# Stick-breaking phase: next pair's q/k projections moved to the pair boundary, with the ScalarE evacuation and weight-split order changed to match

A Trainium2 kernel in raw Bass, reviewed for correctness before it was run.

## The reference

~~~python
import jax, jax.numpy as jnp
from jax import lax
import numpy as np
D_MODEL = 1024
BATCH = 1
SEQ = 1024
DEPTH = 1
CHUNK = 64
HEAD_DIM = 64
RWKV_HEADS = 8
D_RWKV = RWKV_HEADS * HEAD_DIM
SB_HEADS = 8
D_SB = SB_HEADS * HEAD_DIM
DECAY_LORA = 64
AAA_LORA = 64
GATE_LORA = 128
D_FF = 4 * D_MODEL
Q_BLOCK = 128
DEEPNORM_ALPHA = (2.0 * DEPTH) ** 0.25
DEEPNORM_BETA = (8.0 * DEPTH) ** -0.25
LN_EPS = 1e-5
ADALN_EPS = 1e-6
GN_EPS = 64e-5
RW_SIZES = (D_RWKV, D_RWKV, D_RWKV, DECAY_LORA, AAA_LORA, GATE_LORA)
REST_SIZES = (D_SB, D_SB, D_SB, D_MODEL, D_MODEL)
D_SHIFT = sum(RW_SIZES)
D_IN = D_SHIFT + sum(REST_SIZES)
kernel_name = 'rwkv7_stickbreaking_hybrid_deepnorm_adaln'
def _split(t, sizes):
    return jnp.split(t, np.cumsum(sizes)[:-1].tolist(), axis=-1)
def _layernorm(x, g, b):
    x32 = x.astype(jnp.float32)
    mu = jnp.mean(x32, axis=-1, keepdims=True)
    var = jnp.mean(jnp.square(x32 - mu), axis=-1, keepdims=True)
    return (x32 - mu) * lax.rsqrt(var + LN_EPS) * g + b
def _modulate(x, shift, scale):
    x32 = x.astype(jnp.float32)
    mu = jnp.mean(x32, axis=-1, keepdims=True)
    var = jnp.mean(jnp.square(x32 - mu), axis=-1, keepdims=True)
    return (x32 - mu) * lax.rsqrt(var + ADALN_EPS) * (1.0 + scale) + shift
def _rwkv7_scan(r, w, k, v, a, b):
    def step(state, inp):
        r_t, w_t, k_t, v_t, a_t, b_t = inp
        sa = jnp.einsum('bhvk,bhk->bhv', state, a_t)
        state = (state * w_t[:, :, None, :] + sa[..., None] * b_t[:, :, None, :]
                 + v_t[..., None] * k_t[:, :, None, :])
        return state, jnp.einsum('bhvk,bhk->bhv', state, r_t)
    bsz, _, nh, n = r.shape
    xs = tuple(jnp.moveaxis(t, 1, 0) for t in (r, w, k, v, a, b))
    _, y = lax.scan(step, jnp.zeros((bsz, nh, n, n), jnp.float32), xs)
    return jnp.moveaxis(y, 0, 1)
def _stick_breaking(q, k, v):
    bsz, s_len, nh, d = q.shape
    nb = s_len // Q_BLOCK
    scale = d ** -0.5
    qh = q.astype(jnp.float32).transpose(0, 2, 1, 3)
    kh = k.astype(jnp.float32).transpose(0, 2, 1, 3)
    vh = v.astype(jnp.float32).transpose(0, 2, 1, 3)
    qb = qh.reshape(bsz, nh, nb, Q_BLOCK, d).transpose(2, 0, 1, 3, 4)
    key_pos = jnp.arange(s_len)
    def block(args):
        q_blk, i = args
        q_pos = i * Q_BLOCK + jnp.arange(Q_BLOCK)
        mask = key_pos[None, :] < q_pos[:, None]
        z = jnp.einsum('bhqd,bhkd->bhqk', q_blk, kh) * scale
        log_beta = jax.nn.log_sigmoid(z)
        log_1m = jnp.where(mask, jax.nn.log_sigmoid(-z), 0.0)
        between = lax.cumsum(log_1m, axis=3, reverse=True) - log_1m
        att = jnp.where(mask, jnp.exp(log_beta + between), 0.0)
        return jnp.einsum('bhqk,bhkd->bhqd', att, vh)
    o = lax.map(block, (qb, jnp.arange(nb)))
    return o.transpose(1, 0, 3, 2, 4).reshape(bsz, s_len, nh * d)
def _group_norm(y, g, b):
    mu = jnp.mean(y, axis=-1, keepdims=True)
    var = jnp.mean(jnp.square(y - mu), axis=-1, keepdims=True)
    return (y - mu) * lax.rsqrt(var + GN_EPS) * g.reshape(RWKV_HEADS, HEAD_DIM) + b.reshape(RWKV_HEADS, HEAD_DIM)
def _time_mix(h, w_in, mu_shift, rw_w0, rw_w2, rw_a0, rw_a2, rw_g2, rw_kk, rw_ka, rw_rk,
              rw_gn_g, rw_gn_b, w_branch_a, w_branch_b, w_out):
    bsz, s_len, _ = h.shape
    z = h @ w_in
    z_rw, z_rest = z[..., :D_SHIFT], z[..., D_SHIFT:]
    z_prev = jnp.pad(z_rw, ((0, 0), (1, 0), (0, 0)))[:, :s_len]
    z_rw = z_rw + mu_shift * (z_prev - z_rw)
    r, k, v, zw, za, zg = _split(z_rw, RW_SIZES)
    q_sb, k_sb, v_sb, gate_a, gate_b = _split(z_rest, REST_SIZES)
    heads = lambda t: t.reshape(bsz, s_len, RWKV_HEADS, HEAD_DIM).astype(jnp.float32)
    w_log = -jax.nn.softplus(-(rw_w0 + jnp.tanh(zw) @ rw_w2)) - 0.5
    decay = jnp.exp(-jnp.exp(w_log.astype(jnp.float32)))
    a_rate = jax.nn.sigmoid(rw_a0 + za @ rw_a2)
    g = jax.nn.sigmoid(zg) @ rw_g2
    kk = heads(k * rw_kk)
    kk = kk / jnp.maximum(jnp.sqrt(jnp.sum(kk * kk, axis=-1, keepdims=True)), 1e-12)
    k = k * (1.0 + (a_rate - 1.0) * rw_ka)
    rh, kh, vh, ah = heads(r), heads(k), heads(v), heads(a_rate)
    y = _rwkv7_scan(rh, heads(decay), kh, vh, -kk, kk * ah)
    y = _group_norm(y, rw_gn_g, rw_gn_b)
    y = y + jnp.sum(rh * kh * rw_rk, axis=-1, keepdims=True) * vh
    y_a = (y.reshape(bsz, s_len, D_RWKV) * g) @ w_branch_a
    sb_heads = lambda t: t.reshape(bsz, s_len, SB_HEADS, HEAD_DIM)
    o = _stick_breaking(sb_heads(q_sb), sb_heads(k_sb), sb_heads(v_sb))
    y_b = o @ w_branch_b
    merged = jax.nn.sigmoid(gate_a) * y_a + jax.nn.sigmoid(gate_b) * y_b
    return merged @ w_out
def _layer(x, c, w_ada, b_ada, w_in, mu_shift, rw_w0, rw_w2, rw_a0, rw_a2, rw_g2, rw_kk, rw_ka,
           rw_rk, rw_gn_g, rw_gn_b, w_branch_a, w_branch_b, w_out, ln1_g, ln1_b,
           w_ff1, b_ff1, w_ff2, b_ff2, ln2_g, ln2_b):
    ada = jax.nn.silu(c) @ w_ada + b_ada
    sh1, sc1, g1, sh2, sc2, g2 = jnp.split(ada[:, None, :], 6, axis=-1)
    h = _modulate(x, sh1, sc1)
    mix = _time_mix(h, w_in, mu_shift, rw_w0, rw_w2, rw_a0, rw_a2, rw_g2, rw_kk, rw_ka, rw_rk,
                    rw_gn_g, rw_gn_b, w_branch_a, w_branch_b, w_out)
    x = _layernorm(DEEPNORM_ALPHA * x + g1 * mix, ln1_g, ln1_b)
    h = _modulate(x, sh2, sc2)
    ff = jnp.square(jax.nn.relu(h @ w_ff1 + b_ff1)) @ w_ff2 + b_ff2
    return _layernorm(DEEPNORM_ALPHA * x + g2 * ff, ln2_g, ln2_b)
def setup_inputs(seed: int = 0) -> dict:
    key = jax.random.key(seed)
    ks = jax.random.split(key, 28)
    nrm = lambda i, shape, s: jax.random.normal(ks[i], shape, jnp.float32) * s
    L = DEPTH
    beta = DEEPNORM_BETA
    col_scale = jnp.concatenate([
        jnp.ones((2 * D_RWKV,), jnp.float32), jnp.full((D_RWKV,), beta, jnp.float32),
        jnp.ones((DECAY_LORA + AAA_LORA + GATE_LORA + 2 * D_SB,), jnp.float32),
        jnp.full((D_SB,), beta, jnp.float32), jnp.ones((2 * D_MODEL,), jnp.float32)])
    return {
        'x': nrm(0, (BATCH, SEQ, D_MODEL), 1.0),
        'c': nrm(1, (BATCH, D_MODEL), 1.0),
        'w_ada': nrm(2, (L, D_MODEL, 6 * D_MODEL), D_MODEL ** -0.5),
        'b_ada': nrm(3, (L, 6 * D_MODEL), 0.02),
        'w_in': nrm(4, (L, D_MODEL, D_IN), D_MODEL ** -0.5) * col_scale,
        'mu_shift': jax.random.uniform(ks[5], (L, D_SHIFT), jnp.float32),
        'rw_w0': jax.random.uniform(ks[6], (L, D_RWKV), jnp.float32, -6.0, 1.0),
        'rw_w2': nrm(7, (L, DECAY_LORA, D_RWKV), 0.1 * DECAY_LORA ** -0.5),
        'rw_a0': nrm(8, (L, D_RWKV), 0.5),
        'rw_a2': nrm(9, (L, AAA_LORA, D_RWKV), 0.5 * AAA_LORA ** -0.5),
        'rw_g2': nrm(10, (L, GATE_LORA, D_RWKV), GATE_LORA ** -0.5),
        'rw_kk': 0.85 + nrm(11, (L, D_RWKV), 0.05),
        'rw_ka': 1.0 + nrm(12, (L, D_RWKV), 0.05),
        'rw_rk': nrm(13, (L, RWKV_HEADS, HEAD_DIM), 0.1),
        'rw_gn_g': 1.0 + nrm(14, (L, D_RWKV), 0.05),
        'rw_gn_b': nrm(15, (L, D_RWKV), 0.02),
        'w_branch_a': nrm(16, (L, D_RWKV, D_MODEL), beta * D_RWKV ** -0.5),
        'w_branch_b': nrm(17, (L, D_SB, D_MODEL), beta * D_SB ** -0.5),
        'w_out': nrm(18, (L, D_MODEL, D_MODEL), beta * D_MODEL ** -0.5),
        'ln1_g': 1.0 + nrm(19, (L, D_MODEL), 0.05),
        'ln1_b': nrm(20, (L, D_MODEL), 0.02),
        'w_ff1': nrm(21, (L, D_MODEL, D_FF), beta * D_MODEL ** -0.5),
        'b_ff1': nrm(22, (L, D_FF), 0.02),
        'w_ff2': nrm(23, (L, D_FF, D_MODEL), beta * D_FF ** -0.5),
        'b_ff2': nrm(24, (L, D_MODEL), 0.02),
        'ln2_g': 1.0 + nrm(25, (L, D_MODEL), 0.05),
        'ln2_b': nrm(26, (L, D_MODEL), 0.02),
    }
def reference(x, c, w_ada, b_ada, w_in, mu_shift, rw_w0, rw_w2, rw_a0, rw_a2, rw_g2, rw_kk, rw_ka,
              rw_rk, rw_gn_g, rw_gn_b, w_branch_a, w_branch_b, w_out, ln1_g, ln1_b,
              w_ff1, b_ff1, w_ff2, b_ff2, ln2_g, ln2_b):
    in_dtype = x.dtype
    layer_params = (w_ada, b_ada, w_in, mu_shift, rw_w0, rw_w2, rw_a0, rw_a2, rw_g2, rw_kk, rw_ka,
                    rw_rk, rw_gn_g, rw_gn_b, w_branch_a, w_branch_b, w_out, ln1_g, ln1_b,
                    w_ff1, b_ff1, w_ff2, b_ff2, ln2_g, ln2_b)
    for l in range(DEPTH):
        x = _layer(x, c, *[p[l] for p in layer_params])
    return x.astype(in_dtype)
_drawn_inputs = setup_inputs
def setup_inputs(seed=0):
    import zlib
    import numpy as np
    out = dict(_drawn_inputs(seed))
    spreads = {}
    factors = {'b_ada': 5.811,
     'rw_w2': 8.0,
     'rw_a0': 5.136,
     'rw_a2': 4.366,
     'rw_kk': 5.751,
     'rw_ka': 5.86,
     'rw_rk': 2.719,
     'rw_gn_g': 22.148,
     'rw_gn_b': 61.392,
     'ln1_b': 2.959,
     'b_ff1': 8.0,
     'b_ff2': 5.849,
     'ln2_b': 2.806}
    for name, (base, spread) in spreads.items():
        noise = np.random.default_rng([zlib.crc32(name.encode()), seed]).standard_normal(out[name].shape)
        drawn = base * np.exp(spread * noise) if base else spread * noise
        out[name] = __import__('jax').numpy.asarray(drawn.astype(out[name].dtype))
    for name, factor in factors.items():
        out[name] = (out[name] * factor).astype(out[name].dtype)
    return out
~~~

## The kernel before

This version passed the check below.

Parts that the change does not touch are left out, as marked.

~~~python
from contextlib import ExitStack
import numpy as np
import concourse.bass as bass
from concourse import mybir
F32 = mybir.dt.float32
BF16 = mybir.dt.bfloat16
ALU = mybir.AluOpType
ACT = mybir.ActivationFunctionType
ds = bass.ds
P = 128
SEQ = 1024
D = 1024
KT = D // P
TT = SEQ // P
HALF = 512
DR = 512
PAIRS = DR // P
HD = 64
DFF = 4 * D
LORA_W, LORA_A, LORA_G = 64, 64, 128
D_SHIFT = 3 * DR + LORA_W + LORA_A + LORA_G
NSH = D_SHIFT // P
COL_Q, COL_K, COL_V = D_SHIFT, D_SHIFT + DR, D_SHIFT + 2 * DR
COL_GA, COL_GB = D_SHIFT + 3 * DR, D_SHIFT + 3 * DR + D
CH = 64
ALPHA = 2.0 ** 0.25
LN_EPS, ADALN_EPS, GN_EPS = 1e-5, 1e-6, 64e-5
DECAY = float(np.exp(-0.5))
EARLY_OUT = 4
LEVELS = (2, 4, 8, 16)
ROWS = {}
# ... lines 32 to 36 left out
PAIR_ROWS = ("w0", "a0", "kk", "ka", "rk", "gng", "gnb")
CT = {n: i for i, n in enumerate(("ident", "strictT", "inclT", "pairT", "m2", "m4", "m8", "m16", "bones", "neg", "misc"))}
# ... lines 39 to 86 left out
def weight_buffers(es, nc, tag, units):
    return [[es.enter_context(nc.sbuf_tensor(f"{tag}_{n}{u}", [P, KT, P], d)) for u in range(units)]
            for n, d in (("stage", F32), ("whi", BF16), ("wlo", BF16))]
def first_weights(nc, tag, buffers, source):
    stage, hi, lo = buffers
    s_in, s_hi, s_lo = ([nc.alloc_semaphore(f"{tag}_first_{n}{u}") for u in range(len(stage))] for n in ("in", "hi", "lo"))
    def load(sp):
        for u in range(len(stage)):
            for dst, src in source(u, 0):
                sp.dma_start(stage[u][:, dst, :], src).then_inc(s_in[u], 16)
    def split_hi(act, u):
        act.wait_ge(s_in[u], 16 * len(source(u, 0)))
        act.activation(hi[u][:], stage[u][:], ACT.Copy).then_inc(s_hi[u], 1)
    def cut_lo(eng, u):
        eng.wait_ge(s_hi[u], 1)
# ... lines 102 to 105 left out
def split_stream(es, nc, tag, count, units, source, w_used, buffers=None):
    stage, hi, lo = buffers or weight_buffers(es, nc, tag, units)
    done = 0 if buffers is None else 1
    loaded = [nc.alloc_semaphore(f"{tag}_loaded{u}") for u in range(units)]
    hi_ready = [nc.alloc_semaphore(f"{tag}_hi_ready{u}") for u in range(units)]
    lo_ready = [nc.alloc_semaphore(f"{tag}_lo_ready{u}") for u in range(units)]
# ... lines 112 to 122 left out
    st = Net()
    def split_hi(act, i, u):
        act.wait_ge(loaded[u], (i + (1 - done)) * (16 * len(source(u, 0))))
        act.wait_ge(w_used[u], i + 1)
        act.activation(hi[u][:], stage[u][:], ACT.Copy).then_inc(hi_ready[u], 1)
    def cut_lo(pool, i, u):
        pool.wait_ge(hi_ready[u], i + (1 - done))
# ... lines 130 to 150 left out
ADA = {n: i * KT for i, n in enumerate(("sh1", "sc1", "g1", "sh2", "sc2", "g2"))}
ADA_PARTS = 6 * D // HALF
CPH = HALF // P
def phase_start(nc, g, a):
    with ExitStack() as es:
        sb = lambda n, s, d=F32: es.enter_context(nc.sbuf_tensor(n, s, d))
        psum = lambda n, w=HALF: es.enter_context(nc.psum_tensor(n, [P, w], F32))
        sem = lambda n: nc.alloc_semaphore(n)
# ... lines 159 to 180 left out
        NB = 4
# ... lines 182 to 188 left out
        NH = len(pieces)
# ... lines 190 to 200 left out
        def _(sp):
# ... lines 202 to 210 left out
            for y, name in enumerate(PAIR_ROWS):
                sp.dma_start(rows[at8 + y:at8 + 8 * PAIRS:8, :], pair_vecs[name].rearrange("(t p) -> t p", p=P)).then_inc(s_in, 16)
            def chunk(n):
                at = order[n] * HALF
# ... lines 215 to 217 left out
            def late(i):
                sp.wait_ge(s_late, i + 1)
                sp.dma_start(wst[early - 2], w_ada[:, :, ds(i * HALF + early * HALF, HALF)]).then_inc(s_wlate, 16)
            ws.load_step(sp, 0)
            chunk(early - 1)
            sp.wait_ge(s_acc[early % 2], early // 2)
            late(0)
            with sp.Fori(1, steps) as i:
                ws.load_step(sp, i)
                late(i)
        @block.tensor
        def _(pe):
            pe.wait_ge(s_const, 16)
            pe.wait_ge(s_in, n_in)
            pe.transpose(ps[0][:, 0:P], rows[:], g.tile("ident"))
            pe.transpose(ps[0][:, P:P + KT], crows[:], g.const[0:KT, CT["ident"], 0:KT]).then_inc(s_tr, 1)
            def columns(u):
                for c in range(CPH):
                    last = pe.matmul(ada_ps[u][:, c:c + 1], acc[u][:, c * P:(c + 1) * P], g.ones[:, 0:1], start=True, stop=True)
                return last
            def turn(n):
# ... lines 239 to 242 left out
                for j in range(4):
                    last = pe.transpose(h_ps[n % NB][:, j * P:(j + 1) * P], x[4 * h + j][:, kt * P:(kt + 1) * P], g.tile("ident"))
# ... lines 245 to 269 left out
            with pe.Fori(0, steps) as i:
                for u in range(2):
                    pe.wait_ge(ws.lo_ready[u], i + 2)
                    pe.wait_ge(s_raw[u], i + 1)
                    gemm_rows(pe, ps[u], ws.hi[u], ws.lo[u], g.a_hi, g.a_lo, range(KT), range(KT), rest).then_inc(w_used[u], 1)
                    if u == 0:
                        pe.wait_ge(s_late, i + 2)
# ... lines 277 to 280 left out
        def _(act):
# ... lines 282 to 304 left out
            for u in range(2):
                ws.split_hi(act, 0, u)
            act.wait_ge(s_pad, 2)
            with act.Fori(0, steps - 1) as i:
                for u in range(2):
                    act.wait_ge(w_used[u], i + 2)
                    act.wait_ge(s_shift[u], i + 1)
                    act.activation(raw[u][:, 1:SEQ + 1], ps[u][:], ACT.Copy).then_inc(s_raw[u], 1)
                    ws.split_hi(act, i + 1, u)
            for u in range(2):
                act.wait_ge(w_used[u], steps + 1)
                act.wait_ge(s_shift[u], steps)
                act.activation(raw[u][:, 1:SEQ + 1], ps[u][:], ACT.Copy).then_inc(s_raw[u], 1)
        @block.vector
        def _(dve):
# ... lines 320 to 357 left out
            normalise(TT - 1)
            dve.wait_ge(s_tr, 1)
            dve.tensor_copy(g.cols[:], ps[0][:, 0:P + KT]).then_inc(s_cols, 1)
            dve.wait_ge(s_cols, 1)
            ka, cc = at8 + PAIR_ROWS.index("ka"), ROWS["c"][0]
            dve.tensor_scalar(g.cols[:, at8 + 7:at8 + 8 * PAIRS:8], g.cols[:, ka:at8 + 8 * PAIRS:8], -1.0, 1.0, ALU.mult, ALU.add).then_inc(s_tab, 1)
            dve.tensor_copy(g.idb[:], g.tile("ident")).then_inc(s_tab, 1)
            dve.tensor_copy(g.negb[:], g.tile("neg")).then_inc(s_tab, 1)
# ... lines 366 to 406 left out
        def _(pool):
            credit(pool, ws.lo_ready)
            for n in range(0, NH, 2):
                kt, h = pieces[n]
                pool.wait_ge(s_hi, n + 1)
                at = slice(h * HALF, (h + 1) * HALF)
                pool.tensor_tensor(g.a_lo[:, kt, at], hf[n % NB][:], g.a_hi[:, kt, at], ALU.subtract).then_inc(s_lo0, 1)
            ws.split_lo(pool, False)
def gemm_tokens(pe, out, act_hi, act_lo, at, whi, wlo, n, slots, halfway=None):
    k = len(slots)
    for x, slot in enumerate(slots):
        if halfway is not None and x == k // 2:
            halfway()
        for y, (a, w) in enumerate(((act_hi, whi), (act_hi, wlo), (act_lo, whi))):
            last = pe.matmul(out, a[:, slot, at], w[:, x, n], start=(x == 0 and y == 0), stop=(x == k - 1 and y == 2))
    return last
def value_weights(g):
# ... lines 424 to 434 left out
def merge_source(a):
    w, wa, wb = (t[0].rearrange("(k p) n -> p k n", p=P) for t in (a["w_in"], a["w_branch_a"], a["w_branch_b"]))
    def source(u, i):
        if u < 2:
            return [(slice(0, KT), w[:, :, ds(i + (COL_GA, COL_GB)[u], P)])]
        return [(slice(0, PAIRS), wa[:, :, ds(i, P)]), (slice(PAIRS, KT), wb[:, :, ds(i, P)])]
    return source
def values(g):
    return [c[:, PAIRS:KT, :].rearrange("p a n -> p (a n)").bitcast(F32).rearrange("p (a n) -> p a n", a=PAIRS)
            for c in (g.c_hi, g.c_lo)]
def phase_stick(nc, g, a):
    with ExitStack() as es:
        sem = lambda n: nc.alloc_semaphore(n)
        flat = lambda t: t.rearrange("p a n -> p (a n)")
        v = values(g)
        vd = [flat(g.z[:, 10 + 2 * h:12 + 2 * h, :]).rearrange("p (a n) -> p a n", a=PAIRS) for h in range(2)]
        spare = [flat(t[:]).bitcast(F32).rearrange("p (a n) -> p a n", n=SEQ) for t in (g.b_hi, g.b_lo)]
        second = es.enter_context(nc.sbuf_tensor("sb_qk", [P, 2, SEQ], F32))
        o32 = es.enter_context(nc.sbuf_tensor("sb_o32", [P, SEQ], F32))
        qk = [[g.z[:, 4 + u, :] for u in range(2)], [second[:, u, :] for u in range(2)]]
        rest = [g.z[:, 6 + b, :] for b in range(4)]
        attT = [[spare[par][:, e, :].rearrange("p (a n) -> p a n", n=P) for e in range(2)] for par in range(2)]
        prod = [spare[b // 2][:, 2 + b % 2, :] for b in range(4)]
        psum = lambda n, w: es.enter_context(nc.psum_tensor(n, [P, w], F32))
        zps = [psum(f"z_ps{e}", SEQ) for e in range(2)]
        trps = [psum(f"tr_ps{b}", HALF) for b in range(2)]
        ops, gps = psum("o_ps", HALF), psum("g_ps", HALF)
        w_used = [sem(f"sb_used{u}") for u in range(2)]
        s_zero, s_vs, s_dv, s_vd, s_half, s_qk, s_z, s_sig, s_scan, s_tr, s_pv, s_o, s_ohi, s_olo = (
            sem(f"sb_{n}") for n in "zero vs dv vd half qk z sig scan tr pv o ohi olo".split())
        s_tre = [sem(f"sb_tre{b}") for b in range(2)]
        LAST = TT - 1
        NS = PAIRS * TT
        halves = [(1, 0), (0, 0), (1, 1), (0, 1)]
        groups = [(i, e, k0, min(k0 + 4, i + 1)) for i in range(TT) for e in range(2) for k0 in range(0, i + 1, 4)]
        NG = len(groups)
        assert NG % 2 == 0
        of_unit = {(i, e): [x for x, gr in enumerate(groups) if gr[:2] == (i, e)] for i in range(TT) for e in range(2)}
        turned = lambda n, e: n // TT * NG + of_unit[n % TT, e][-1] + 1
        ws = split_stream(es, nc, "sb", PAIRS, 2, qk_source(a), w_used, qk_buffers(g))
        load_next, split_next, cut_next, _ = first_weights(nc, "mg", g.merge_buffers, merge_source(a))
        block = es.enter_context(nc.Block())
        @block.sync
        def _(sp):
# ... lines 479 to 481 left out
            sp.dma_start(vd[1][0:1, :, 0:P], v[0][P - 1:P, :, HALF - P:HALF]).then_inc(s_vs, 16)
            ws.load(sp)
            load_next(sp)
        @block.gpsimd
        def _(pool):
            credit(pool, ws.free)
            def output(p):
                pool.wait_ge(s_ohi, p + 1)
                pool.tensor_tensor(g.c_lo[:, p + PAIRS, :], o32[:], g.c_hi[:, p + PAIRS, :], ALU.subtract).then_inc(s_olo, 1)
            for u in (1, 0):
                ws.cut_lo(pool, 1, u)
            for p in range(PAIRS):
                if p:
                    output(p - 1)
                if p + 2 < PAIRS:
                    for u in (1, 0):
                        ws.cut_lo(pool, p + 2, u)
            for u in range(3):
                cut_next(pool, u)
            output(PAIRS - 1)
        @block.vector
        def _(dve):
# ... lines 504 to 506 left out
            for h in range(2):
                dve.tensor_tensor(flat(v[h]), flat(vd[h]), flat(v[h]), ALU.subtract).then_inc(s_dv, 1)
                dve.wait_ge(s_dv, h + 1)
                dve.tensor_copy(flat(vd[h][0:P - 1]), flat(v[h][0:P - 1])).then_inc(s_vd, 1)
            for n in range(NS):
                nk = (n % TT + 1) * P
                for e in range(2):
                    b = 2 * (n % 2) + e
                    dve.wait_ge(s_sig, 2 * n + e + 1)
                    if n >= 2:
                        dve.wait_ge(s_tr, turned(n - 2, e))
                    m = rest[b][:, 0:nk][:, ::-1]
                    dve.tensor_tensor_scan(prod[b][:, 0:nk][:, ::-1], m, m, 1.0, ALU.mult, ALU.bypass).then_inc(s_scan, 1)
        @block.tensor
        def _(pe):
            credit(pe, w_used)
            def project(p, x, c0, c1, out):
                u, h = halves[x]
                if c0 == 0:
                    if h == 0:
                        pe.wait_ge(ws.lo_ready[u], p + 2)
                    if p:
                        pe.wait_ge(s_qk, p * 4 + x)
                for kt in range(c0, c1):
                    for y, (w_part, a_part) in enumerate(((ws.hi[u], g.a_hi), (ws.hi[u], g.a_lo), (ws.lo[u], g.a_hi))):
                        mm = pe.matmul(out, w_part[:, kt, :], a_part[:, kt, h * HALF:(h + 1) * HALF], start=(kt == 0 and y == 0),
                                       stop=(kt == KT - 1 and y == 2))
                if c1 == KT:
                    mm.then_inc(s_half if h == 0 else w_used[u], 1)
            def first_pair(x):
                u, h = halves[x]
                project(0, x, 0, KT, zps[u][:, h * HALF:(h + 1) * HALF])
            def scores(n):
                p, i = n // TT, n % TT
                nk = (i + 1) * P
# ... lines 542 to 546 left out
                if i == HALF // P:
                    pe.wait_ge(s_qk, p * 4 + 4)
                for b in range(0, nk, HALF):
                    b1 = min(nk, b + HALF)
                    for e in range(2):
                        rows = slice(HD * e, HD * e + HD)
                        pe.matmul(zps[e][:, b:b1], q[rows, i * P:(i + 1) * P], k[rows, b:b1], start=True, stop=True)
                for e in range(2):
                    pe.matmul(zps[e][:, i * P:nk], g.idb[:], g.negb[:], start=False, stop=True, skip_group_check=True).then_inc(s_z, 1)
            def turn(n, e):
                p, i = n // TT, n % TT
                pe.wait_ge(s_scan, 2 * n + e + 1)
                for x in of_unit[i, e]:
                    _, _, k0, k1 = groups[x]
                    if p * NG + x >= 2:
                        pe.wait_ge(s_tre[x % 2], (p * NG + x) // 2)
                    for kt in range(k0, k1):
                        last = pe.transpose(trps[x % 2][:, (kt - k0) * P:(kt - k0 + 1) * P], prod[2 * (n % 2) + e][:, kt * P:(kt + 1) * P],
                                            g.tile("ident"))
                    last.then_inc(s_tr, 1)
            def outputs(n, part):
                p, i = n // TT, n % TT
                mid = (i + 2) // 2
                if part == 0:
                    for e in range(2):
                        for x in of_unit[i, e]:
                            pe.wait_ge(s_tre[x % 2], (p * NG + x) // 2 + 1)
                    if n == 0:
                        pe.wait_ge(s_vd, 2)
                    if n:
                        pe.wait_ge(s_o, n)
                for kt in (range(0, mid), range(mid, i + 1))[part]:
                    of = vd if kt == i else v
                    for e in range(2):
                        at = kt % 4 * P + HD * e
                        last = pe.matmul(ops[HD * e:HD * e + HD, n % 4 * P:(n % 4 + 1) * P], of[kt // 4][:, p, at:at + HD],
                                         attT[n % 2][e][:, kt, :], start=(kt == 0), stop=(kt == i))
                if part == (i > 0):
                    last.then_inc(s_pv, 1)
            for x in range(3):
                first_pair(x)
            scores(0)
            first_pair(3)
            for n in range(NS):
                p, i = n // TT, n % TT
                if n + 1 < NS:
                    scores(n + 1)
                if p + 1 < PAIRS:
                    project(p + 1, i // 2, i % 2 * (KT // 2), (i % 2 + 1) * (KT // 2), gps[:])
                for e in range(2):
                    turn(n, e)
                    if n:
                        outputs(n - 1, e)
            for part in range(2):
                outputs(NS - 1, part)
        @block.scalar
        def _(act):
            def breaks(n):
                nk = (n % TT + 1) * P
                for e in range(2):
                    act.wait_ge(s_z, 2 * n + e + 1)
                    if n >= 2:
                        act.wait_ge(s_scan, 2 * (n - 2) + e + 1)
                    act.activation(rest[2 * (n % 2) + e][:, 0:nk], zps[e][:, 0:nk], ACT.Sigmoid, scale=-HD ** -0.5).then_inc(s_sig, 1)
            def projected(p, x, src):
                u, h = halves[x]
                if h == 0:
                    act.wait_ge(s_half, p * 2 + x + 1)
                else:
                    act.wait_ge(w_used[u], p + 2)
                act.activation(qk[p % 2][u][:, h * HALF:(h + 1) * HALF], src, ACT.Copy).then_inc(s_qk, 1)
            def first_pair(x):
                u, h = halves[x]
                projected(0, x, zps[u][:, h * HALF:(h + 1) * HALF])
            def evacuated(n):
                p, i = n // TT, n % TT
                for e in range(2):
                    for x in of_unit[i, e]:
                        _, _, k0, k1 = groups[x]
                        act.wait_ge(s_tr, p * NG + x + 1)
                        if n >= 2:
                            act.wait_ge(s_pv, n - 1)
                        act.activation(attT[n % 2][e][:, k0:k1, :].rearrange("p a n -> p (a n)"), trps[x % 2][:, 0:(k1 - k0) * P],
                                       ACT.Copy).then_inc(s_tre[x % 2], 1)
            def output(n):
                p, i = n // TT, n % TT
                act.wait_ge(s_pv, n + 1)
                if i == 0 and p:
                    act.wait_ge(s_olo, p)
                act.activation(o32[:, i * P:(i + 1) * P], ops[:, n % 4 * P:(n % 4 + 1) * P], ACT.Copy).then_inc(s_o, 1)
                if i == LAST:
                    act.wait_ge(s_o, n + 1)
                    act.activation(g.c_hi[:, p + PAIRS, :], o32[:], ACT.Copy).then_inc(s_ohi, 1)
            for x in range(3):
                first_pair(x)
            breaks(0)
            first_pair(3)
            for u in (1, 0):
                ws.split_hi(act, 1, u)
            for n in range(NS):
                p, i = n // TT, n % TT
                if n + 1 < NS:
                    breaks(n + 1)
                if p + 1 < PAIRS and i % 2:
                    projected(p + 1, i // 2, gps[:])
                evacuated(n)
                if n:
                    output(n - 1)
                if p + 2 < PAIRS and i >= 6:
                    ws.split_hi(act, p + 2, (1, 0)[i - 6])
                if p + 1 == PAIRS and i < 3:
                    split_next(act, i)
            output(NS - 1)
def phase_recurrence(nc, g, a):
    with ExitStack() as es:
        sb = lambda n, s=(P, HALF), d=F32: es.enter_context(nc.sbuf_tensor(f"rec_{n}", list(s), d))
        sem = lambda n: nc.alloc_semaphore(f"rws_{n}")
        NB, NT, NC = 8, 4, 8
        wa_s, g_s = sb("wa_s", (P, P)), sb("g_s", (P, P))
        pc, pt = sb("pc", (P, 8)), sb("pt", (P, 2))
        th, zgs = g.z[:, NSH - 2, :], g.z[:, NSH - 1, :]
        sg, av, cum, eN, kkr, tmp, k2 = (sb(n) for n in "sg av cum eN kkr tmp k2".split())
        eE, eI = sg, cum
        ar = [sb(f"ar{f}", (P, NT, 2, P)) for f in range(2)]
        rk = [sb(f"rk{f}") for f in range(2)]
        wc = [sb(f"wc{f}", (P, NC)) for f in range(2)]
        bt, kt_, bh, kh, vt = (sb(n) for n in "bt kt bh kh vt".split())
        bn, kn, vn = (sb(n, (P, NT, P)) for n in "bn kn vn".split())
        rhs = sb("rhs", (P, NB, P))
        ma, mk = (t[:, PAIRS:KT, :].rearrange("p a n -> p (a n)").bitcast(F32).rearrange("p (b x n) -> p b x n", x=2, n=P)
                  for t in (g.c_hi, g.c_lo))
        X, T, TTr = sb("X", (P, NB, P)), sb("T", (P, NB, P)), sb("TT", (P, NB, P))
        gt, st, sbd = sb("gt", (P, NC, P)), sb("st", (P, NC + 1, HD)), sb("sbd", (P, NC, P))
        zt, ysb, yc = sb("zt"), sb("ysb"), sb("yc")
        M = [es.enter_context(nc.psum_tensor(f"rw_main{b}", [P, HALF], F32)) for b in range(4)]
        F = [es.enter_context(nc.psum_tensor(f"rw_front{b}", [P, HALF], F32)) for b in range(2)]
        T0, T1 = [es.enter_context(nc.psum_tensor(f"rw_tail{b}", [P, HALF], F32)) for b in range(2)]
        names = ("wa gs th zero pc pt lora sg a kkr sq ss rk cum cumE t k2 ssm rt rn kk aN eI eN eE wc AT RT VT BT KT BhT KhT "
                 "M1 M1e pair TT0 M2 M2e nat natE mv mvE T1 T1e X Xe TX T Tt Tte u ue nu wm tw pq Z ze G ge H S0 S sbd ch Y "
                 "vw vhi vlo vmm vout ysb mean yc sqy var sd ri bo bv gm y1 y2 y3 y4 yhi ylo").split()
        s = {n: sem(n) for n in names}
        U, Um, Wm, PQ = rhs, T, X, rhs
        v_stage, v_hi, v_lo = value_weights(g)
        v = values(g)
        load_next, split_next, cut_next, _ = first_weights(nc, "sb", qk_buffers(g), qk_source(a))
        block = es.enter_context(nc.Block())
        c8 = lambda t: t[:].rearrange("p (c n) -> p c n", n=CH)
        c4 = lambda t: t[:].rearrange("p (j n) -> p j n", n=P)
        bank = lambda b: M[b][:].rearrange("p (j n) -> p j n", n=P)
        col = lambda n: pc[:, n:n + 1]
        W0, A0, KK, KA, RK, GG, GB, OMKA = range(8)
        def zs(off, t):
            tile = t.p + (off + t.dp) if not isinstance(t.p, int) else t.p + off + t.dp
            return g.z[:, ds(tile, 1), t.f * HALF:(t.f + 1) * HALF].rearrange("p a n -> p (a n)")
        def wait(eng, t, name, k=1, j=None):
            if t is not None:
                eng.wait_ge(s[name], t.count(k, k if j is None else j))
        run = lambda eng, *parts: turns(eng, PAIRS, *parts)
        @block.sync
        def _(sp):
            for p in range(PAIRS):
                cols = slice(p * P, (p + 1) * P)
                if p:
# ... lines 710 to 714 left out
                sp.dma_start(g_s[:], a["rw_g2"][0][:, cols]).then_inc(s["gs"], 16)
            sp.wait_ge(s["rk"], 2 * PAIRS)
            sp.wait_ge(s["RT"], 2 * PAIRS)
            sp.dma_start(v_stage, a["w_in"][0].rearrange("(k p) n -> p k n", p=P)[:, :, COL_V:COL_V + DR]).then_inc(s["vw"], 16)
            sp.wait_ge(s["vlo"], KT)
# ... lines 720 to 758 left out
        def _(act):
# ... lines 760 to 780 left out
            def front3(t):
                if t is None:
                    act.wait_ge(s["vw"], 16)
                    for kt in range(KT):
                        act.activation(v_hi[:, kt, :], v_stage[:, kt, :], ACT.Copy).then_inc(s["vhi"], 1)
                    return
                wait(act, t, "ssm")
                act.activation(tmp[:], tmp[:], ACT.Sqrt).then_inc(s["rt"], 1)
            def tail1(t):
# ... lines 790 to 792 left out
                for e in range(2):
                    r = slice(HD * e, HD * e + HD)
                    act.activation(sbd[r, :, r], st[r, 0:NC, :], ACT.Copy).then_inc(s["sbd"], 1)
            def tail2(t):
                if t is None:
                    return
                wait(act, t.before(), "yhi")
                wait(act, t, "Y")
                act.activation(ysb[:], T1[:], ACT.Copy).then_inc(s["ysb"], 1)
            def tail3(t):
                if t is not None:
                    wait(act, t, "yc")
                    act.activation(ysb[:], yc[:], ACT.Square).then_inc(s["sqy"], 1)
            def tail4(t):
                if t is not None:
                    wait(act, t, "var")
                    act.activation(ysb[:], T0[:], ACT.Sqrt, bias=g.misc(4), scale=1.0 / HD).then_inc(s["sd"], 1)
            def tail5(t):
                if t is not None:
                    wait(act, t, "y4")
                    act.activation(g.c_hi[:, ds(t.p + t.dp, 1), t.f * HALF:(t.f + 1) * HALF].rearrange("p a n -> p (a n)"),
                                   yc[:], ACT.Copy).then_inc(s["yhi"], 1)
            def level(t, lv):
                for h in range(2):
                    wait(act, t, "Tt", 8, 2 * lv + h + 1)
                    act.activation(TTr[:, 4 * h:4 * h + 4, :], bank(2 * (lv % 2) + h), ACT.Copy).then_inc(s["Tte"], 1)
            def turn(t):
                last, nxt = t.before(), t.after()
                for h in range(2):
                    wait(act, t, "T1", 2, h + 1)
                    act.activation(T[:, 4 * h:4 * h + 4, :], bank(h), ACT.Copy).then_inc(s["T1e"], 1)
                wait(act, t, "nat", 4, 1)
                act.activation(rhs[:].rearrange("p (e j) n -> p e j n", e=2)[:, :, :, 0:HD],
                               M[2][:].rearrange("p (j e n) -> p e j n", e=2, n=HD), ACT.Copy).then_inc(s["natE"], 1)
                for x, (b, dst) in enumerate(((3, bn), (0, kn), (1, vn))):
                    wait(act, t, "nat", 4, x + 2)
                    act.activation(dst[:].rearrange("p j n -> p (j n)"), M[b][:], ACT.Copy).then_inc(s["natE"], 1)
                tail1(last)
                wait(act, t, "mv")
                act.activation(rhs[:, :, HD:P], M[2][:].rearrange("p (b n) -> p b n", n=HD), ACT.Copy).then_inc(s["mvE"], 1)
                front1(nxt)
                tail2(last)
# ... lines 835 to 842 left out
                for h in range(2):
                    wait(act, t, "u", 2, h + 1)
                    act.activation(U[:, 4 * h:4 * h + 4, :], bank(h), ACT.Copy).then_inc(s["ue"], 1)
                    act.activation(Um[:, 4 * h:4 * h + 4, :], bank(h), ACT.Copy, scale=g.misc(0)).then_inc(s["ue"], 1)
                for h in range(2):
                    wait(act, t, "nu", 2, h + 1)
                    act.activation(Wm[:, 4 * h:4 * h + 4, :], bank(2 + h), ACT.Copy, scale=g.misc(1)).then_inc(s["wm"], 1)
                tail5(last)
                for h in range(2):
                    wait(act, t, "G", 2, h + 1)
                    for e in range(2):
                        r = slice(HD * e, HD * e + HD)
                        act.activation(gt[r, h::2, r], M[3 - 2 * h][r, 0:4 * HD].rearrange("p (j n) -> p j n", n=HD), ACT.Copy).then_inc(s["ge"], 1)
            def prologue(t):
                act.wait_ge(s["th"], 2)
# ... lines 858 to 860 left out
            def epilogue(t):
                for tt in range(TT):
# ... lines 863 to 867 left out
                    act.activation(v[tt // 4][:, :, tt % 4 * P:tt % 4 * P + P], M[tt % 4][:].rearrange("p (a n) -> p a n", n=P),
                                   ACT.Copy).then_inc(s["vout"], 1)
            run(act, prologue, turn, epilogue)
        @block.vector
        def _(dve):
# ... lines 873 to 965 left out
            full = lambda n, w: g.tile(n).unsqueeze(1).to_broadcast([P, w, P])
# ... lines 967 to 1021 left out
        def _(pe):
            ident, bones = g.tile("ident"), g.tile("bones")
            def lora(t):
                if t is None:
                    return
                tok = slice(t.f * HALF, (t.f + 1) * HALF)
                if not t.f:
                    pe.wait_ge(s["wa"], (t.p + t.dp) * 32 + 32)
                wait(pe, t.before(), "ssm")
# ... lines 1031 to 1227 left out
def phase_merge(nc, g, a):
    with ExitStack() as es:
        sb = lambda n, s, d=F32: es.enter_context(nc.sbuf_tensor(f"mg_{n}", s, d))
        sem = lambda n: nc.alloc_semaphore(f"mgs_{n}")
# ... lines 1232 to 1234 left out
        ps = [es.enter_context(nc.psum_tensor(f"mg_ps{u}", [P, SEQ], F32)) for u in range(4)]
# ... lines 1236 to 1256 left out
        def _(pe):
            credit(pe, w_used)
            with pe.Fori(0, KT) as i:
                for u in range(2):
                    pe.wait_ge(ws.lo_ready[u], i + 2)
                    pe.wait_ge((s_sa, s_sb)[u], i + 1)
                    gemm_rows(pe, ps[u], ws.hi[u], ws.lo[u], g.a_hi, g.a_lo, range(KT), range(KT)).then_inc(w_used[u], 1)
                pe.wait_ge(ws.lo_ready[2], i + 2)
                pe.wait_ge(s_pa, i + 1)
                gemm_rows(pe, ps[2], ws.hi[2], ws.lo[2], g.c_hi, g.c_lo, range(PAIRS), range(PAIRS)).then_inc(s_ya, 1)
                pe.wait_ge(s_pb, i + 1)
                gemm_rows(pe, ps[3], ws.hi[2], ws.lo[2], g.c_hi, g.c_lo, range(PAIRS, KT), range(PAIRS, KT)).then_inc(w_used[2], 1)
        @block.scalar
        def _(act):
            credit(act, [s_sa, s_sb])
            def step(i, last):
# ... lines 1273 to 1278 left out
                if last:
                    act.wait_ge(s_ya, KT)
                    act.wait_ge(s_wout, 16)
                    for kt in range(EARLY_OUT):
                        act.activation(g.c_hi[:, kt, :], g.x1[:, kt, :], ACT.Copy).then_inc(s_ohi, 1)
                act.wait_ge(s_m, i + 1)
                act.activation(g.b_hi[:, ds(i, 1), :].rearrange("p a n -> p (a n)"), m[:], ACT.Copy).then_inc(s_hi, 1)
                if not last:
                    ws.split_hi(act, i + 1, 2)
# ... lines 1288 to 1306 left out
def gate_rows(es, nc, g):
    diag = [es.enter_context(nc.sbuf_tensor(f"gr_diag{u}", [P, CPH, P], F32)) for u in range(2)]
    ps = [es.enter_context(nc.psum_tensor(f"gr_ps{u}", [P, HALF], F32)) for u in range(2)]
    s_diag, s_mm, s_row = (nc.alloc_semaphore(f"gr_{n}") for n in "diag mm row".split())
    jobs = [(g.g1, "g1", 0), (g.g1, "g1", 1), (g.g2, "g2", 0), (g.g2, "g2", 1)]
    def diagonals(dve):
        for x, (_, name, h) in enumerate(jobs):
# ... lines 1314 to 1316 left out
            dve.tensor_tensor(diag[x % 2][:], g.tile("ident").unsqueeze(1).to_broadcast([P, CPH, P]),
# ... lines 1318 to 1324 left out
    def store(act):
        for x, (dst, _, h) in enumerate(jobs):
            act.wait_ge(s_mm, x + 1)
            act.activation(dst[:, h * HALF:(h + 1) * HALF], ps[x % 2][:], ACT.Copy).then_inc(s_row, 1)
    return diagonals, spread, store, (s_row, len(jobs))
def ff_half(pe, out, hi, lo, g, h):
# ... lines 1331 to 1335 left out
def phase_out(nc, g, a):
    with ExitStack() as es:
        sb = lambda n, s=(P, D), d=F32: es.enter_context(nc.sbuf_tensor(f"ou_{n}", list(s), d))
        psum = lambda n: es.enter_context(nc.psum_tensor(f"ou_{n}", [P, D], F32))
        names = "seen vec brow mm gm y s1 v1 sd1 r1 n1 gain bias keep s2 v2 sd2 r2 n2 turn hf hi lo whi wlo".split()
        s = {n: nc.alloc_semaphore(f"ous_{n}") for n in names}
        s_x = [nc.alloc_semaphore(f"ous_x{u}") for u in range(2)]
# ... lines 1343 to 1376 left out
        def _(act):
            for kt in range(EARLY_OUT, KT):
                act.activation(whi[:, kt, :], g.x1[:, kt, :], ACT.Copy).then_inc(s["whi"], 1)
            store(act)
            def piece(t):
# ... lines 1382 to 1389 left out
                wait(act, t, "hf", KT)
                act.activation(g.a_hi[:, :, tok(t)], hf[:], ACT.Copy).then_inc(s["hi"], 1)
            def second(t):
                wait(act, t, "r2", 2)
# ... lines 1394 to 1483 left out
        def _(pe):
            def rest():
                pe.wait_ge(s["wlo"], KT - EARLY_OUT)
            def turned_tile(t):
# ... lines 1488 to 1491 left out
                for kt in range(KT):
                    last = pe.transpose(turned[:, kt * P:(kt + 1) * P], yn[t.f][:, kt * P:(kt + 1) * P], g.tile("ident"))
# ... lines 1494 to 1517 left out
def ff_weights(nc, g, a):
# ... lines 1519 to 1521 left out
    loaded, hi_ready, ff.lo_ready, ff.used = ([nc.alloc_semaphore(f"ff1_{n}{u}") for u in range(2)] for n in "in hi lo used".split())
    def load(sp, m, u, col):
        sp.wait_ge(ff.lo_ready[u], m + 1)
        sp.dma_start(stage[u], w1[:, :, ds(col, P)]).then_inc(loaded[u], 16)
    def split_hi(act, m, u):
        act.wait_ge(loaded[u], m * 16)
        act.wait_ge(ff.used[u], m + 1)
        act.activation(ff.hi[u], stage[u], ACT.Copy).then_inc(hi_ready[u], 1)
    def split_lo(pool, m, u):
        pool.wait_ge(hi_ready[u], m)
# ... lines 1532 to 1534 left out
def phase_mlp(nc, g, a, out):
    with ExitStack() as es:
        sb = lambda n, s, d=F32: es.enter_context(nc.sbuf_tensor(f"ff_{n}", s, d))
        sem = lambda n: nc.alloc_semaphore(f"ffs_{n}")
        GT = 4
        NGR = DFF // P // GT
# ... lines 1541 to 1545 left out
        ps2 = [es.enter_context(nc.psum_tensor(f"ff_ps2_{u}", [P, HALF], F32)) for u in range(4)]
# ... lines 1547 to 1550 left out
        NO = 2 * TT
# ... lines 1552 to 1582 left out
        def _(act):
            b1 = ROWS["bff1"][0]
            def group(gr, par, last):
                for t in range(GT):
# ... lines 1587 to 1592 left out
                    act.wait_ge(s_sq[u], m + 1)
                    act.activation(g.c_hi[:, GT * par + t, :], r[u][:], ACT.Copy).then_inc(s_uhi[u], 1)
            def split2(gr, par):
                act.wait_ge(s_m2, gr * GT + GT)
                for k in range(GT):
                    act.activation(hi2[par][:, k, :], st2[:, k, :], ACT.Copy).then_inc(s_h2, 1)
            def first():
                group(0, 0, False)
# ... lines 1601 to 1712 left out
def setup(nc, es):
    g = Net()
    sb = lambda n, s, d=F32: es.enter_context(nc.sbuf_tensor(n, s, d))
# ... lines 1716 to 1730 left out
def build(nc, a, out):
    with ExitStack() as es:
        g = setup(nc, es)
        g.z = es.enter_context(nc.sbuf_tensor("z", [P, NSH, SEQ], F32))
# ... lines 1735 to 1739 left out
        with ExitStack() as both:
            g.b_hi, g.b_lo = (both.enter_context(nc.sbuf_tensor(n, [P, KT, SEQ], BF16)) for n in ("b_hi", "b_lo"))
# ... lines 1742 to 1747 left out
            g.ps = [es.enter_context(nc.psum_tensor(f"tokens_ps{u}", [P, D], F32)) for u in range(2)]
# ... lines 1749 to 1752 left out
_INS = ["x", "c", "w_ada", "b_ada", "w_in", "mu_shift", "rw_w0", "rw_w2", "rw_a0", "rw_a2", "rw_g2", "rw_kk", "rw_ka", "rw_rk",
        "rw_gn_g", "rw_gn_b", "w_branch_a", "w_branch_b", "w_out", "ln1_g", "ln1_b", "w_ff1", "b_ff1", "w_ff2", "b_ff2",
        "ln2_g", "ln2_b"]
def kernel(**inputs):
# ... lines 1757 to 1761 left out
    aps = {n: nc.dram_tensor(n, v.shape, mybir.dt.from_np(v.dtype), kind="ExternalInput").ap() for n, v in arrays.items()}
    out = nc.dram_tensor("out", [1, SEQ, D], F32, kind="ExternalOutput").ap()
# ... lines 1764 to 1767 left out
~~~

## The change

The change gathers the next pair's four q/k projection halves into the last step of the current pair, instead of spreading half-projections over all eight steps. They are interleaved with that step's transposes and output matmuls, so TensorE has dense work while the next pair's scores wait for their operands. ScalarE mirrors the order: `evacuated` is split per head so that projection copies fall between the two heads. The bf16 weight split moves to the first two steps of the following pair, once the weight buffers are free again.

~~~diff
--- before.py
+++ after.py
@@ -588,16 +588,21 @@
             scores(0)
             first_pair(3)
             for n in range(NS):
                 p, i = n // TT, n % TT
-                if n + 1 < NS:
+                boundary = i == LAST and p + 1 < PAIRS
+                if n + 1 < NS and not boundary:
                     scores(n + 1)
-                if p + 1 < PAIRS:
-                    project(p + 1, i // 2, i % 2 * (KT // 2), (i % 2 + 1) * (KT // 2), gps[:])
                 for e in range(2):
+                    if boundary:
+                        project(p + 1, e, 0, KT, gps[:])
                     turn(n, e)
                     if n:
                         outputs(n - 1, e)
+                if boundary:
+                    project(p + 1, 2, 0, KT, gps[:])
+                    scores(n + 1)
+                    project(p + 1, 3, 0, KT, gps[:])
             for part in range(2):
                 outputs(NS - 1, part)
         @block.scalar
         def _(act):
@@ -617,18 +622,17 @@
                 act.activation(qk[p % 2][u][:, h * HALF:(h + 1) * HALF], src, ACT.Copy).then_inc(s_qk, 1)
             def first_pair(x):
                 u, h = halves[x]
                 projected(0, x, zps[u][:, h * HALF:(h + 1) * HALF])
-            def evacuated(n):
+            def evacuated(n, e):
                 p, i = n // TT, n % TT
-                for e in range(2):
-                    for x in of_unit[i, e]:
-                        _, _, k0, k1 = groups[x]
-                        act.wait_ge(s_tr, p * NG + x + 1)
-                        if n >= 2:
-                            act.wait_ge(s_pv, n - 1)
-                        act.activation(attT[n % 2][e][:, k0:k1, :].rearrange("p a n -> p (a n)"), trps[x % 2][:, 0:(k1 - k0) * P],
-                                       ACT.Copy).then_inc(s_tre[x % 2], 1)
+                for x in of_unit[i, e]:
+                    _, _, k0, k1 = groups[x]
+                    act.wait_ge(s_tr, p * NG + x + 1)
+                    if n >= 2:
+                        act.wait_ge(s_pv, n - 1)
+                    act.activation(attT[n % 2][e][:, k0:k1, :].rearrange("p a n -> p (a n)"), trps[x % 2][:, 0:(k1 - k0) * P],
+                                   ACT.Copy).then_inc(s_tre[x % 2], 1)
             def output(n):
                 p, i = n // TT, n % TT
                 act.wait_ge(s_pv, n + 1)
                 if i == 0 and p:
@@ -644,17 +648,23 @@
             for u in (1, 0):
                 ws.split_hi(act, 1, u)
             for n in range(NS):
                 p, i = n // TT, n % TT
-                if n + 1 < NS:
+                boundary = i == LAST and p + 1 < PAIRS
+                if n + 1 < NS and not boundary:
                     breaks(n + 1)
-                if p + 1 < PAIRS and i % 2:
-                    projected(p + 1, i // 2, gps[:])
-                evacuated(n)
+                for e in range(2):
+                    if boundary:
+                        projected(p + 1, e, gps[:])
+                    evacuated(n, e)
+                if boundary:
+                    projected(p + 1, 2, gps[:])
+                    breaks(n + 1)
+                    projected(p + 1, 3, gps[:])
                 if n:
                     output(n - 1)
-                if p + 2 < PAIRS and i >= 6:
-                    ws.split_hi(act, p + 2, (1, 0)[i - 6])
+                if 1 <= p and p + 1 < PAIRS and i < 2:
+                    ws.split_hi(act, p + 1, (1, 0)[i])
                 if p + 1 == PAIRS and i < 3:
                     split_next(act, i)
             output(NS - 1)
 def phase_recurrence(nc, g, a):
~~~

## The check

The check is the build for the chip, then a run in the instruction-level simulator with its race detector on. The run must end, and the outputs must be finite and agree with the reference within bounds. The ways it can end:

A. it passes
B. a data race: two accesses to the same memory (SBUF, PSUM or DRAM) that nothing orders, a PSUM bank conflict among them
C. a semaphore race: a wait that different increments can meet, or an increment or clear that is not ordered with a wait and can change what the wait sees
D. deadlock or hang: instructions wait on each other for ever, whether the build finds the cycle, the simulator stops, or the run times out
E. NaN or inf turns up in an output or on the way
F. wrong values: finite, but they differ from the reference by more than the check allows
G. a read of memory that was never written or still holds another tile's data, or an access out of bounds
H. the build refuses the kernel: no space, an operand or instruction that the hardware rules do not allow, or a check of the builder such as low-precision accumulation
I. the chip stops the program with an error

## The review, before the run

The schedule has 4 pairs of 8 steps, `NS` = 32. Boundary steps are n = 7, 15 and 23.

**Projection bank `gps`.** One bank serves all four halves. `project(p, x, ...)` waits `s_qk >= p*4 + x`. At n = 7 that is 4, 5, 6 and 7, each met by the preceding `projected` on ScalarE. `projected` waits `s_half` (3 and 4 for pair 1) or `w_used[u] >= 3`. PE order is P0, turn e0, P1, turn e1, P2, scores, P3. ScalarE order is the same, with `breaks` matching scores. No cycle here.

**Scores at the boundary.** `scores(0)` already runs after only three projections, so its elided wait can ask for at most `p*4 + 3`. `projected(p+1, 2)` precedes `breaks(n+1)`, so that count is reached. The i = 4 wait for `p*4 + 4` is met later. The score banks were last read by `breaks(7)` in the previous step.

**`qk` double buffer.** Pair 1 writes `second`, which is unused until then. Pair 2 writes `g.z` tiles 4 and 5 at n = 15, long after pair 0's scores. Safe.

**Transposes and `attT`.** `evacuated(n, e)` keeps its group order and waits. At n = 7 it needs `s_pv >= 6`, from `outputs(5)` during step 6. The `s_tre` parity counts are unchanged. `outputs(6)` needs `s_o >= 6`, from `output(5)` in ScalarE's step 6. Safe.

**Weight buffer reuse.** `split_hi(act, p+1, u)` waits `w_used[u] >= p+2`. With the credit and pair 0, that count means pair p's projections are finished. They finish at the boundary before pair p starts. The overwrite is ordered.

**Pool order against the moved split.** This is the place that deserves the least trust, because the gpsimd stream was not changed. Its in-order sequence is:
- `cut_lo(1,1)`, `cut_lo(1,0)`
- at p = 0: `cut_lo(2,1)`, `cut_lo(2,0)`
- at p = 1: `output(0)`, then `cut_lo(3, ...)`

So `output(0)`, the first increment of `s_olo`, stands behind both cuts for pair 2.

Previously those cuts were fed at n = 6 and 7 by `ws.split_hi(act, p + 2, (1, 0)[i - 6])`, before any ScalarE wait on `s_olo`. Now the splits for pair 2 come at n = 8 (u = 1) and n = 9 (u = 0), each after `output(n - 1)` in the loop body.

Tracing ScalarE:
- n = 8: `output(7)` copies the last tile of pair 0 and raises `s_ohi` to 1. `split_hi(act, 2, 1)` then runs, and Pool can do `cut_lo(2,1)`.
- n = 9: `output(8)` has p = 1, i = 0, so `if i == 0 and p:` leads to `act.wait_ge(s_olo, p)` with p = 1. `split_hi(act, 2, 0)` follows only after this call.

Tracing Pool: `cut_lo(pool, 2, 0)` waits `hi_ready[0] >= i + (1 - done)`. Buffers are passed in, so `done` is 1 and the threshold is 2. `hi_ready[0]` has received one increment, from `split_hi(act, 1, 0)`. The second comes from the split at n = 9.

ScalarE therefore waits for `s_olo` = 1 from Pool's `output(0)`. Pool waits for `hi_ready[0]` = 2 from a split that stands behind ScalarE's wait. The earlier `first_weights` split uses its own semaphores and does not help. The only visible Pool credit is `ws.free`; a credit on `s_olo` would have left `o32` unprotected in the passing version. Both engines stop, then TensorE starves on `s_tre` and `s_o`, and VectorE on `s_sig`.

**Earlier failures.** Up to n = 9 no unordered access or ambiguous semaphore count appears. Shapes, dtypes, allocation and arithmetic are unchanged: each projection is still 24 accumulated matmuls into one 512-column bank.

Chances: A 3%, B 2%, C 1%, D 91%, E 0.5%, F 1%, G 0.5%, H 0.5%, I 0.5%.

Forecast: D

## The result

The version deadlocked.

~~~text
DeadlockException: Deadlock detected!
simulate(): machine quiescent with 24 timeline(s) still parked — deadlock:
  core 0 I-11540: parked on SemWait { wait: SyncWait { sync_type: semaphore, id: 122, ant_name: Some("sb_lo_ready0"), wait_mode: sem_ge_reg, wait_value: None, wait_reg: Some("SP_tmp_4998") }, receive_overhead_ns: 0 }
  core 0 I-5033: parked on SemWait { wait: SyncWait { sync_type: semaphore, id: 120, ant_name: Some("sb_hi_ready0"), wait_mode: sem_ge_imm, wait_value: Some(2), wait_reg: None }, receive_overhead_ns: 35 }
  core 0 I-5035: parked on DeviceAcquire { device: Engine { engine: Pool, component: WAIT_STAGE }, role: OTHER, parts: DeviceParts { mask: 65535, mode: 0 } }
  core 0 I-5037: parked on DeviceAcquire { device: Engine { engine: Pool, component: WAIT_STAGE }, role: OTHER, parts: DeviceParts { mask: 65535, mode: 0 } }
  core 0 I-5039: parked on DeviceAcquire { device: Engine { engine: Pool, component: WAIT_STAGE }, role: OTHER, parts: DeviceParts { mask: 65535, mode: 0 } }
  core 0 I-5041: parked on DeviceAcquire { device: Engine { engine: Pool, component: WAIT_STAGE }, role: OTHER, parts: DeviceParts { mask: 65535, mode: 0 } }
  core 0 I-5043: parked on DeviceAcquire { device: Engine { engine: Pool, component: WAIT_STAGE }, role: OTHER, parts: DeviceParts { mask: 65535, mode: 0 } }
  core 0 I-5045: parked on DeviceAcquire { device: Engine { engine: Pool, component: WAIT_STAGE }, role: OTHER, parts: DeviceParts { mask: 65535, mode: 0 } }
  core 0 I-5047: parked on DeviceAcquire { device: Engine { engine: Pool, component: WAIT_STAGE }, role: OTHER, parts: DeviceParts { mask: 65535, mode: 0 } }
  core 0 I-5049: parked on DeviceAcquire { device: Engine { engine: Pool, component: WAIT_STAGE }, role: OTHER, parts: DeviceParts { mask: 65535, mode: 0 } }
  core 0 I-5126: parked on SemWait { wait: SyncWait { sync_type: semaphore, id: 109, ant_name: Some("sb_sig"), wait_mode: sem_ge_imm, wait_value: Some(23), wait_reg: None }, receive_overhead_ns: 11 }
  core 0 I-5766: parked on DeviceAcquire { device: Engine { engine: PE, component: WAIT_STAGE }, role: OTHER, parts: DeviceParts { mask: 65535, mode: 0 } }
  core 0 I-5766: parked on SemWait { wait: SyncWait { sync_type: semaphore, id: 113, ant_name: Some("sb_o"), wait_mode: sem_ge_imm, wait_value: Some(9), wait_reg: None }, receive_overhead_ns: 29 }
  core 0 I-5767: parked on DeviceAcquire { device: Engine { engine: PE, component: WAIT_STAGE }, role: OTHER, parts: DeviceParts { mask: 65535, mode: 0 } }
[cut]
~~~

## The repair

A later version passed the same check. Against the failing version:

~~~diff
--- before.py
+++ after.py
@@ -487,21 +487,21 @@
             credit(pool, ws.free)
             def output(p):
                 pool.wait_ge(s_ohi, p + 1)
                 pool.tensor_tensor(g.c_lo[:, p + PAIRS, :], o32[:], g.c_hi[:, p + PAIRS, :], ALU.subtract).then_inc(s_olo, 1)
             for u in (1, 0):
                 ws.cut_lo(pool, 1, u)
             for p in range(PAIRS):
                 if p:
                     output(p - 1)
-                if p + 2 < PAIRS:
+                if 1 <= p and p + 1 < PAIRS:
                     for u in (1, 0):
-                        ws.cut_lo(pool, p + 2, u)
+                        ws.cut_lo(pool, p + 1, u)
             for u in range(3):
                 cut_next(pool, u)
             output(PAIRS - 1)
         @block.vector
         def _(dve):
             dve.memset(vd[0][0:1, :, 0:P], 0.0).then_inc(s_zero, 1)
             dve.wait_ge(s_zero, 1)
             dve.wait_ge(s_vs, 16 * 5)
             for h in range(2):
~~~

## Why

**Place of the fault.** The change moved one producer on ScalarE and left its consumer on the gpsimd engine where it was. The old split, `ws.split_hi(act, p + 2, (1, 0)[i - 6])`, ran at steps n = 6 and 7 for pair 2. The new one, guarded by `if 1 <= p and p + 1 < PAIRS and i < 2:`, runs at n = 8 (u = 1) and n = 9 (u = 0). In each step it stands after `if n: output(n - 1)`.

**Code order on ScalarE.**
- Step 8 runs `output(7)`, which raises `s_ohi` to 1, then `split_hi(act, 2, 1)`.
- Step 9 runs `breaks(10)`, `evacuated(9, 0)`, `evacuated(9, 1)`, `output(8)`, then `split_hi(act, 2, 0)`.
- `output(8)` has p = 1 and i = 0, so it executes `act.wait_ge(s_olo, p)` with 1.

**Code order on Pool.** The cuts come in the order `cut_lo(1, 1)`, `cut_lo(1, 0)`, `cut_lo(2, 1)`, `cut_lo(2, 0)`. Only then, at p = 1, comes `output(0)`, which makes the first increment of `s_olo`.

**Who waits for whom.** Pool stands at `cut_lo(2, 0)`. The buffers are passed in, so `done` is 1 and the threshold `i + (1 - done)` is 2. `hi_ready[0]` holds 1, from `split_hi(act, 1, 0)`. The second increment belongs to the split behind ScalarE's `output(8)`. ScalarE stands in `output(8)`, waiting for `output(0)`, which is behind Pool's cut.

**Match with the message.**
- `sb_hi_ready0` with value 2 is the Pool wait. Eight further entries are parked on Pool's `WAIT_STAGE`.
- `sb_sig` with value 23 is `2 * n + e + 1` for n = 11, e = 0. The last `breaks` completed was therefore `breaks(10)`, which gives 22 and puts ScalarE inside step 9 or at the first waits of step 10; the `sb_o` value decides for step 9.
- `sb_o` with value 9 is `outputs(9, 0)` on TensorE. `output(0)` to `output(7)` give 8, and the ninth would come from the blocked `output(8)`.
- `sb_lo_ready0` is an SP wait whose register value is not printed.

**The repair.** Two edits act together. The guard becomes `if 1 <= p and p + 1 < PAIRS:` and the call becomes `ws.cut_lo(pool, p + 1, u)`. The same cuts, for pairs 2 and 3, are made with the same thresholds, one trip later. Each pair of cuts now follows `output(p - 1)` in code order. At p = 1, `output(0)` needs only `s_ohi` = 1 from step 8 and raises `s_olo` to 1. `output(8)` passes, `split_hi(act, 2, 0)` runs and the cut proceeds.

The edit also removes a second instance. In the failing order, `cut_lo(3, 0)` stood before `output(1)`. Its split at n = 17 stood behind `output(16)`, which waits for `s_olo` = 2. That second cycle was never reached in the run.

This is a cure: the circular order is gone and the wait that protects `o32` remains. No line of the repair is idle, and the TensorE reordering of the change is untouched by it. Placing the ScalarE split ahead of `output(n - 1)` would also break the cycle by the same count (not run).

**Not settled.** The message is cut before any line naming `sb_olo`. ScalarE's own wait is inferred from the code and from the three values above.

## On a chip

By the code it would hang on a chip too: each of two in-order instruction streams waits for a semaphore increment that stands later in the other, whatever the timing. The Trainium skill's "Debugging Trainium Hangs" lists an unsatisfiable set of semaphore waits as a usual cause of kernel hangs; no chip run is shown.

## The review in hindsight

The review was right in letter, place and mechanism. The deciding step was to write out the Pool stream that the diff did not touch, note that "`output(0)`, the first increment of `s_olo`, stands behind both cuts for pair 2", and set it against ScalarE's order at n = 9. The threshold it computed for `hi_ready[0]`, 2, is the value in the message.

One detail is loose: "TensorE starves on `s_tre` and `s_o`". ScalarE finishes both `evacuated(9, e)` calls before it blocks, so the `s_tre` waits of `turn(10, 0)` and `outputs(9, 0)` are met. TensorE stops at `s_o` = 9 alone, as the message shows. Counting ScalarE's calls in step 9 up to `output(8)` would have shown this.

## What to carry to other kernels

When a producer is moved to a later place on one engine, write out the in-order stream of each consumer engine, including those the change leaves alone. For each increment that stands behind the moved item's consumer, check that the producer engine does not now wait for it before reaching the moved producer. Unchanged semaphore totals and thresholds do not show this: here the repair kept every count and changed only the order of two kinds of work on one engine.
